# A change to a kernel

A Trainium2 kernel in raw Bass. Each change is traced through the code before it is run; then its result is given, and at the end why.

## The inputs

From the reference program:

~~~python
D_MODEL = 1024
BATCH = 1
SEQ = 256
DEPTH = 2
CTX_LEN = 256
GRID_W = 64
N_BRANCH = 4
BRANCH_W = D_MODEL // 2
RET_HEADS = 4
RET_DH = BRANCH_W // RET_HEADS
RET_CHUNK = 128
SC_KERNEL = 3
CF_KERNEL = 31
ATT_HEADS = 8
ATT_KV_HEADS = 2
ATT_DH = BRANCH_W // ATT_HEADS
ATT_KV_W = ATT_KV_HEADS * ATT_DH
ATT_BLOCK = 128
WINDOW = 128
ROPE_BASE = 10000.0
ROPE_AXIS_FREQS = ATT_DH // 4
EPS = 1e-6
NEG_INF = -1e30
IN_NAMES = ('ret_q', 'ret_k', 'ret_v', 'ret_z',
            'sc_b', 'sc_c', 'sc_x', 'sc_z',
            'cf_glu', 'cf_z',
            'att_q', 'att_k', 'att_v', 'att_z',
            'merge_gates')
IN_SIZES = (BRANCH_W, BRANCH_W, BRANCH_W, BRANCH_W,
            BRANCH_W, BRANCH_W, BRANCH_W, BRANCH_W,
            2 * BRANCH_W, BRANCH_W,
            BRANCH_W, ATT_KV_W, ATT_KV_W, BRANCH_W,
            N_BRANCH * D_MODEL)
IN_TOTAL = sum(IN_SIZES)
N_MIXERS = 2
N_A = (DEPTH + 1) // 2
N_B = DEPTH // 2
D_RNN = D_MODEL
RG_BLOCKS = 4
def setup_inputs(seed=0):
    out = dict(first_inputs(seed))
    for name, value in second_inputs(seed + 1).items():
        if name != "x":
            out[name + "_2"] = value
    return out
def setup_inputs(seed=0):
    import zlib
    import numpy as np
    out = dict(_drawn_inputs(seed))
    spreads = {}
    factors = {'cf_conv_b': 6.894,
     'cf_ln_b': 8.0,
     'att_sink': 8.0,
     'ffn_conv_b_2': 7.082,
     'rg_conv_b_2': 4.303,
     'rg_ba_2': 48.635,
     'rg_bx_2': 22.341,
     'gla_b_alpha_2': 8.0}
    for name, (base, spread) in spreads.items():
        noise = np.random.default_rng([zlib.crc32(name.encode()), seed]).standard_normal(out[name].shape)
        drawn = base * np.exp(spread * noise) if base else spread * noise
        out[name] = jnp.asarray(drawn.astype(out[name].dtype))
    for name, factor in factors.items():
        out[name] = (out[name] * factor).astype(out[name].dtype)
    return out
~~~

## The kernel

This version passes the check below. Parts that the changes do not touch are left out, as marked.

~~~python
from contextlib import ExitStack
import numpy as np
import concourse.bass as bass
from concourse import mybir
F32 = mybir.dt.float32
F32R = mybir.dt.float32r
ACT = mybir.ActivationFunctionType
ALU = mybir.AluOpType
AX_X = mybir.AxisListType.X
P = 128
D = 1024
KT = D // P
S = 256
# ... lines 14 to 29 left out
EPS = 1e-6
# ... lines 31 to 39 left out
LATE_N = S + 2
# ... lines 41 to 57 left out
HALF = P // 2
LATE = len(LEVELS) * HALF
def offsets(sizes):
    at, out = 0, {}
# ... lines 62 to 65 left out
PARAM_AT, N_PARAM = offsets(PARAMS)
TABLE_AT, N_TABLE = offsets(TABLES)
class Steps:
    def __init__(self, sem, known):
        self.sem, self.known, self.n, self.now = sem, known, 0, {}
    def does(self, *names):
        self.n += 1
        for name in names:
            assert name not in self.now, name
            self.now[name] = self.n
        return self.sem, 1
    def did(self, name):
        if name in self.now:
            return self.sem, self.now[name]
        return self.sem, (self.known[name] if self.known is not None else 1)
def program(nc, io, counts):
    ctx = ExitStack()
    with ctx:
# ... lines 84 to 89 left out
        vector = Steps(sem("vector_done"), counts["vector"])
        scalar = Steps(sem("scalar_done"), counts["scalar"])
        def emptied(name):
# ... lines 93 to 109 left out
        params, tables = sbuf("params", N_PARAM), sbuf("tables", N_TABLE)
# ... lines 111 to 120 stand in the diff
                      for w in w_parts)
        def param(name, *dims):
            at, n = PARAM_AT[name]
            ap = params[:, at:at + n]
            if len(dims) == 1:
                return ap.rearrange("p (a b) -> p a b", a=dims[0])
            if len(dims) == 2:
                return ap.rearrange("p (a b c) -> p a b c", a=dims[0], b=dims[1])
            if len(dims) == 3:
                return ap.rearrange("p (a b c d) -> p a b c d", a=dims[0], b=dims[1], c=dims[2])
            return ap
        def table(name):
            at, n = TABLE_AT[name]
# ... lines 134 to 140 left out
        at = TABLE_AT["ahead"][0]
# ... lines 142 to 146 left out
        arena_r = sbuf("arena_r", arena_cols, F32R)
# ... lines 148 to 171 left out
        state = carve(16128, HEADS, 2, P)
# ... lines 173 to 179 stand in the diff
            return (both_lo if lo else both_hi)[:, k, :]
        def parts_of(at):
            return arena_r[:, at:at + BT * 2 * S].rearrange("p (t s) -> p t s", t=BT)
# ... lines 183 to 202 left out
        xc, gel, rr, tt_, ix, a2 = (carve(6168 + 2048 * i, KT, S) for i in range(6))
# ... lines 204 to 212 left out
        head_sums, head_dev, head_inv = (carve(17664 + 8 * i, 8) for i in range(3))
# ... lines 214 to 223 stand in the diff
        stats = sbuf("stats", 4 * S)[:]
        stat, stat2 = stats[:, 0:2 * S], stats[:, 2 * S:4 * S]
        c2_row = sbuf("c2_row", D)[:]
        exps = (act_t[0], act_t[1], stat, stat2)
        small = sbuf("small", 256)
# ... lines 229 to 258 left out
        def x_half(t, h):
            return xT[:, 4 * t + 2 * h:4 * t + 2 * h + 2, S:2 * S]
        def x_tile(t, n):
            return xT[:, 4 * t + n, S:2 * S]
# ... lines 263 to 267 left out
        z_hi, z_lo = (arena_r[:, c:c + P].rearrange("p (t s) -> p t s", t=KT) for c in (2048, 2048 + P))
# ... lines 269 to 275 left out
        def row_sums(t):
# ... lines 277 to 283 stand in the diff
            return small[:, 12 + t:13 + t]
        def x_sums(t):
            return small[:, 14 + 2 * t:16 + 2 * t]
        def x_total(t):
            return small[:, 18 + t:19 + t]
        def x_dev(t):
            return small[:, 20 + t:21 + t]
        def x_inv(t):
            return small[:, 22 + t:23 + t]
        def two(t):
            return t[:].rearrange("p (a s) -> p a s", a=2)
        def pair_tile(k):
            return dve_t[k // 2][:, S * (k % 2):S * (k % 2) + S]
        def bank(name):
            return psum[bank_at[name] % BANKS]
        stream, w_units, unit_of = [], [], {}
# ... lines 300 to 317 left out
        def unit_parts(u):
            n, half, _, _, rows = w_units[u]
# ... lines 320 to 428 left out
        def side_tiles(l):
# ... lines 430 to 432 left out
            first, mid = (2, (1, 3)) if l == 0 else (2 * BT, (1,))
# ... lines 434 to 451 left out
        def _(pe):
            state_ = dict(bank=0, layer=0)
# ... lines 454 to 466 left out
            def keep_clock(n):
                b = state_["bank"]
                if b >= BANKS:
                    pe.wait_ge(*emptied(order[b - BANKS]))
                for _ in range(n):
                    pe.matmul(psum[b % BANKS][:, 0:S], ones, tables[:, 0:S], start=True, stop=True)
# ... lines 473 to 483 left out
            def part(h, s0):
                return lambda k, n: h[:, k, s0:s0 + n]
            def tokens(views):
                return lambda k, n: views[state_["layer"]][:, k, 0:n]
            def three_products(out, ws, k, hi, lo, start, stop):
                pe.matmul(out, ws[0][:, k, :], hi, start=start, stop=False)
                pe.matmul(out, ws[0][:, k, :], lo, start=False, stop=False)
                return pe.matmul(out, ws[1][:, k, :], hi, start=False, stop=stop)
# ... lines 492 to 573 left out
            for l in range(2):
# ... lines 575 to 626 left out
                first, in_ret, in_step = side_tiles(l)
# ... lines 628 to 661 left out
                def ret_out(hd, g):
# ... lines 663 to 669 left out
                    for t in range(ST):
                        rows = out[:, P * t:P * t + P]
# ... lines 672 to 688 left out
                def att_scores(i):
                    g, t, q = att[i]
                    keys = 0 if g == 0 else S
                    for s in range(2):
                        name = f"as {l}.{i}.{s}"
                        rows = slice(64 * s, 64 * s + 64)
# ... lines 695 to 772 left out
            def turn_x(i):
# ... lines 774 to 779 left out
                m.then_inc(*tensor.does(f"filled x turned {i}"))
            def gain_rows(tag):
                pe.wait_ge(*scalar.did(f"row diag {tag}"))
                for i in range(2):
# ... lines 784 to 787 left out
                    m.then_inc(*tensor.does(f"filled gain row {tag}.{i}"))
            def norm_turned(tag, name):
                outs = []
                for t in range(ST):
                    for k in range(KT):
                        if k % 4 == 0:
                            pe.wait_ge(*vector.did(f"x {tag}.{t}.{k // 4}"))
                        if t == 0 and k % 2 == 0:
                            outs.append(open_bank(f"{name} turned {k // 2}"))
# ... lines 797 to 807 stand in the diff
                    if c == len(slabs):
                        slabs.append(take(f"w rgo {c}"))
                        outs.append([open_bank(f"rows {tag}.{c}.{i}") for i in range(ST)])
                    m = pe.matmul(outs[c][t][:, 0:2 * P], xc[:, k, P * t:P * t + P], slabs[c][:, k, :],
                                  start=k == 0, stop=k == KT - 1)
                    if k == KT - 1:
                        m.then_inc(*tensor.does(f"filled rows {tag}.{c}.{t}", *([f"used w rgo {c}"] if t == ST - 1 else [])))
# ... lines 815 to 823 left out
                        products(1, k, t)
# ... lines 825 to 833 stand in the diff
                for group in groups:
# ... lines 835 to 849 left out
            def row_units(name, slabs):
                tiles = [k for at, n in slabs for k in range(at, at + n)]
                return [(f"{name}{i}", tiles[ROW_K * i:ROW_K * i + ROW_K]) for i in range(len(tiles) // ROW_K)]
            def down(l):
                for c in range(2):
# ... lines 855 to 862 stand in the diff
                project_group(todo[:GROUP], S, both_parts(f"n3 {l}"), behind=BEHIND)
# ... lines 864 to 869 stand in the diff
            late = (lambda k, n: g_hi[:, k, :]), (lambda k, n: g_lo[:, k, :])
            pe.wait_ge(*scalar.did("shift hi n2 0"))
            pe.wait_ge(*vector.did("shift lo n2 0"))
            project_group([f"rgx {n}" for n in range(GROUP)], LATE_N, both_parts("x2"), *late, before=last_sum)
            for n in range(GROUP, KT):
                project(f"rgx {n}", LATE_N, *late)
            for h in range(2):
                for nm in ("rga", "rgx2"):
                    slab = "w rga" if nm == "rga" else "w rgx"
                    w = take(slab)
                    for n in range(4 * h, 4 * h + 4):
                        gblk, j = n // 2, n % 2
                        out = open_bank(f"{nm} {n}")
                        for i in range(2):
                            pe.wait_ge(*vector.did(f"xc {2 * gblk + i}"))
# ... lines 885 to 899 left out
            z_bank = open_bank("gla z")
            pe.wait_ge(*scalar.did("z hi"))
            pe.wait_ge(*vector.did("z lo"))
# ... lines 903 to 909 stand in the diff
            project_group(["glaq 0", "glaq 1", "glaq 2"], S, ready, before=z_product, behind=BEHIND)
# ... lines 911 to 919 left out
            def project_rows(kind, c, t):
                name = f"{kind} rows {c}.{t}"
                out = open_bank(name)[:, 0:2 * S]
                for u, ks in row_units(f"{kind} {c}.", BLOCK_SLABS):
# ... lines 924 to 930 stand in the diff
                    if done:
# ... lines 932 to 944 left out
            for n in range(GLA_H * ST):
# ... lines 946 to 952 left out
                for q in range(len(LEVELS)):
                    for h in range(2):
                        c = slice(sl.start + HALF * h, sl.start + HALF * h + HALF)
                        rows = slice(HALF * h, HALF * h + HALF)
# ... lines 957 to 964 left out
                if t == 1:
# ... lines 966 to 972 stand in the diff
                for n in range(2 * hd, 2 * hd + 2):
                    out = open_bank(f"gla turned {n}")
                    for t in range(ST):
                        m = pe.transpose(out[:, P * t:P * t + P], gla_o[:, t, P * n:P * n + P], ident)
                    m.then_inc(*tensor.does(f"filled gla turned {n}"))
# ... lines 978 to 1001 left out
        def _(sp):
# ... lines 1003 to 1032 left out
            for n, (name, src, _) in enumerate(stream):
# ... lines 1034 to 1052 left out
                if name == "w cf_z 0.0":
                    sp.wait_ge(*vector.did(f"expo 0.{HEADS - 1}"))
                    sp.wait_ge(*scalar.did(f"q_dec 0.{HEADS - 1}"))
                    sp.dma_start(shapes, io["c_rows"][:, 0:2 * D]).then_inc(c_rows_landed, 16)
# ... lines 1057 to 1071 left out
            for t in range(ST):
                for h in range(2):
                    sp.wait_ge(*vector.did(f"out row {t}.{h}"))
# ... lines 1075 to 1078 left out
        def _(act):
# ... lines 1080 to 1088 left out
            def split_to(last):
                while fed["n"] <= last:
                    u = fed["n"]
                    act.wait_ge(*landed(w_units[u][0]))
                    if u >= PARTS:
                        act.wait_ge(*tensor.did(f"used unit {u - PARTS}"))
                    src, hi, _ = unit_parts(u)
                    nc.scalar.activation(hi, src, ACT.Copy)\
                        .then_inc(*scalar.does(f"hi {u}"))
                    fed["n"] += 1
            def first_units(tile):
                split_to(unit_of[tile] + PARTS - 1)
            def late_parts(name, src, ready, gain, hi, k):
                act.wait_ge(*ready)
                nc.scalar.activation(hi[:, k, 2:LATE_N], src, ACT.Identity, scale=gain).then_inc(*scalar.does(f"hi {name}.{k}"))
            def shift_high(name, hi, shift):
                nc.scalar.activation(hi[:, :, 0:2], shift.unsqueeze(2).broadcast_to([P, KT, 2]), ACT.Copy)\
                    .then_inc(*scalar.does(f"shift hi {name}"))
            def square_tile(name, n, k, src, ready, read, **kw):
# ... lines 1108 to 1110 left out
                nc.scalar.activation(act_t[k % 4][:, 0:n], src, ACT.Square, **kw).then_inc(*scalar.does(f"sq {name}.{k}"))
            def late_evacuate(name, dst, func=ACT.Identity, also=()):
                act.wait_ge(*vector.did("scaled " + name))
                out = bank(name)
                nc.scalar.activation(dst, out[:, 2:LATE_N], func, bias=late_bias(name))\
                    .then_inc(*scalar.does(*also, f"emptied {name}"))
# ... lines 1117 to 1119 left out
            def square_all(name, n, tiles, src, ready=None, also=None):
                for k in range(tiles):
                    if ready:
                        act.wait_ge(*ready(k))
                    if k >= 4:
                        act.wait_ge(*tensor.did(f"summed {name}.{k - 4}"))
# ... lines 1126 to 1138 left out
            def shift_col(i):
                name = f"shift {i}"
                act.wait_ge(*tensor.did("filled " + name))
                for j in range(2):
                    a = nc.scalar.activation(mod1[0][:, 2 * i + j, :], bank(name)[:, 2 * j:2 * j + 2], ACT.Identity,
                                             bias=param("b_mod", 2)[:, 0, 2 * i + j:2 * i + j + 1])
# ... lines 1145 to 1169 left out
            at = PARAM_AT["decay"][0]
# ... lines 1171 to 1173 left out
            for i in range(6):
                row = c2_row if i >= 4 else c_rows[:, i // 2, :]
                evacuate(f"c row {i}", row[:, 512 * (i % 2):512 * (i % 2) + 512],
                         also=["c rows 1"] if i == 3 else ["c2 row"] if i == 5 else [])
            for l in range(2):
# ... lines 1179 to 1206 left out
                def normed_high(part, g, k):
                    act.wait_ge(*vector.did(f"normed {part}.{k}"))
                    nc.scalar.activation(h_hi[:, k, S * g:S * g + S], normed_at(g, k), ACT.Identity,
                                         bias=mod1[1][:, k, g:g + 1]).then_inc(*scalar.does(f"hi {part}.{k}"))
# ... lines 1211 to 1250 left out
                first, in_ret, in_step = side_tiles(l)
# ... lines 1252 to 1294 left out
                for i in range(len(att) + 1):
                    if i < len(att):
# ... lines 1297 to 1300 left out
                        for s in range(2):
# ... lines 1302 to 1304 left out
                            nc.scalar.activation(exps[o + s][:, 0:n], bank(name)[:, 0:n], ACT.Exp, scale=ATT_SCALE,
                                                 bias=soft_m[:, o + s:o + s + 1], accum_out=soft_s[:, o + s:o + s + 1])\
                                .then_inc(*scalar.does(f"att_e {l}.{i}.{s}", "emptied " + name))
# ... lines 1308 to 1334 left out
                nc.scalar.activation(head_stats[2], head_stats[1], ACT.Sqrt, scale=1.0 / P, bias=eps)\
                    .then_inc(*scalar.does(f"dev gv {l}"))
# ... lines 1337 to 1405 left out
                else:
                    act.wait_ge(*vector.did("fin_gain"))
                    nc.scalar.activation(fin_root, fin_w2, ACT.Sqrt, bias=eps).then_inc(*scalar.does("fin_root"))
# ... lines 1409 to 1429 left out
            def sum_squares(src, ready, scratch, total, name):
                act.wait_ge(*ready)
                nc.scalar.activation(scratch, src, ACT.Square, accum_out=total).then_inc(*scalar.does(name))
            def row_sum(tag, c, t, n=2 * S):
                if c:
# ... lines 1435 to 1445 stand in the diff
                nc.scalar.activation(dst, src, ACT.Sqrt, scale=1.0 / D, bias=bias).then_inc(*scalar.does(name))
            def row_root(tag, t):
                c = last_rows[tag]
# ... lines 1449 to 1457 stand in the diff
                                     scale=gain2[l][:, q, n:n + 1])\
                    .then_inc(*scalar.does(*([f"row diag {tag}"] if n == KT - 1 else [])))
            def gain_out(tag, i):
                evacuate(f"gain row {tag}.{i}", gain_row(tag)[:, 2 * i:2 * i + 2, :], also=[f"gain row {tag}.{i}"])
            def boundary(tag, name, first, gain, factors, shift):
                c = last_rows[tag]
# ... lines 1464 to 1499 stand in the diff
                for i in range(11):
# ... lines 1501 to 1511 left out
                    for j in range(2):
                        n = 2 * i + j
                        act.wait_ge(*vector.did(f"conv ffg {l}.{n}"))
                        if n >= 4:
                            act.wait_ge(*vector.did(f"ff_act {l}.{n - 4}"))
# ... lines 1517 to 1523 left out
                    if l == 0 and i == KT:
                        act.wait_ge(*vector.did("x fin.1.1"))
                        nc.scalar.activation(z_hi, param("gla_z", KT), ACT.Copy).then_inc(*scalar.does("z hi"))
# ... lines 1527 to 1541 left out
                row_root(tag, 0)
                row_sum(tag, 1, 1)
# ... lines 1544 to 1550 stand in the diff
                split_to(min(unit_of["rgx 0"] + PARTS + n, unit_of["rgx 7"]))
                late_evacuate(f"rgx {n}", xb_pad[:, n, RG_K - 1:], also=[f"xb {n}"])
                act.wait_ge(*scalar.did(f"xb {n}"))
                nc.scalar.activation(xc[:, n, :], xb_pad[:, n, 0:S], ACT.Identity, scale=rw[:, 0, n:n + 1],
                                     bias=rb[:, n:n + 1]).then_inc(*scalar.does(f"xc0 {n}"))
# ... lines 1556 to 1589 left out
                high_tile("rg", xc, "rg_y", n)
# ... lines 1591 to 1608 left out
            for hd in range(GLA_H):
                evacuate(f"alpha {hd}", le[:, hd, :], ACT.Abs, [f"le {hd}"], last=False,
                         bias=param("gla_b")[:, hd:hd + 1])
# ... lines 1612 to 1621 left out
            for k in range(KT):
                act.wait_ge(*vector.did(f"lo n2 1.{k}"))
# ... lines 1624 to 1638 left out
            for i in range(2 * PLAIN):
                evacuate(f"glav {i}", gv[:, i % 2, rows_of(i)], also=[f"gv {i}"])
                if i < 3:
                    level_exp(2 * i + 2)
                    level_exp(2 * i + 3)
# ... lines 1644 to 1655 stand in the diff
                if n % 2:
                    evacuate(f"cross {n // 2}", attT[:, n // 2, 0, P:S], also=[f"cross {n // 2}"])
                elif n == 0:
                    split_to(unit_of["glar 0.3"])
# ... lines 1660 to 1665 left out
            for hd in range(GLA_H):
                for t in range(ST):
                    i = ST * hd + t
                    act.wait_ge(*tensor.did(f"filled go {hd}"))
                    if i:
                        act.wait_ge(*scalar.did(f"head sum {i - 1}"))
                    nc.scalar.activation(act_t[t][:, 0:S], bank(f"go {hd}")[:, 256 * t:256 * t + 256], ACT.Square,
                                         accum_out=head_sums[:, i:i + 1]).then_inc(*scalar.does(f"head sum {i}"))
            act.wait_ge(*scalar.did("head sum 7"))
            nc.scalar.activation(head_dev, head_sums, ACT.Sqrt, scale=1.0 / (2 * P), bias=eps).then_inc(*scalar.does("head dev"))
# ... lines 1676 to 1691 left out
        def _(dve):
            def step(ins, *names):
                ins.then_inc(*vector.does(*names))
            def after(name):
                dve.wait_ge(*vector.did(name))
            def filled(name):
                dve.wait_ge(*tensor.did("filled " + name))
            def settled():
                dve.wait_ge(vector.sem, vector.n)
            def inverse(name, n):
                settled()
                dve.wait_ge(*scalar.did(f"dev {name}"))
# ... lines 1704 to 1727 left out
            def shift_low(name, hi, lo, shift):
                dve.wait_ge(*scalar.did(f"shift hi {name}"))
# ... lines 1730 to 1739 left out
            def split_to(last):
                while fed["n"] <= last:
                    u = fed["n"]
                    dve.wait_ge(*scalar.did(f"hi {u}"))
                    if u >= PARTS:
                        dve.wait_ge(*tensor.did(f"used unit {u - PARTS}"))
                    src, hi, lo = unit_parts(u)
                    step(nc.vector.tensor_tensor(lo, src, hi.bitcast(F32), ALU.subtract),
                         f"lo {u}", *(["used " + stream[w_units[u][0]][0]] if w_units[u][3] else []))
                    fed["n"] += 1
            def low_part(name, dst, src, hi):
                dve.wait_ge(*scalar.did("hi " + name))
                step(nc.vector.tensor_tensor(dst, src, hi.bitcast(F32), ALU.subtract), "lo " + name)
# ... lines 1753 to 1801 left out
            def decays():
                at = PARAM_AT["decay"][0]
# ... lines 1804 to 1836 left out
            for l in range(2):
# ... lines 1838 to 2176 left out
                dve.wait_ge(*scalar.did(f"dev gv {l}"))
# ... lines 2178 to 2262 left out
                for n in range(KT):
# ... lines 2264 to 2276 left out
                        mod_blocks(blocks[len(blocks) // 2:] if n % 2 else blocks[:len(blocks) // 2])
# ... lines 2278 to 2292 stand in the diff
                step(nc.vector.tensor_scalar(row_total(t), row_sums(t)[:, 0:1], 1.0 / D, EPS, ALU.mult, ALU.add),
                     *(names if last_rows[tag] == 1 else [f"row part {tag}.{t}"]))
                if last_rows[tag] == 2:
                    dve.wait_ge(*scalar.did(f"row sum {tag}.1.{t}"))
# ... lines 2297 to 2314 stand in the diff
            def x_inverse(tag, t):
                dve.wait_ge(*scalar.did(f"x dev {tag}.{t}"))
                step(nc.vector.reciprocal(x_inv(t), x_dev(t)), f"x inv {tag}.{t}")
                after(f"x inv {tag}.{t}")
            def x_added(tag, t, h):
                step(nc.vector.scalar_tensor_tensor(x_half(t, h), y_rows(t)[:, 2 * h:2 * h + 2, :], row_inv(t),
                                                    x_half(t, h), ALU.mult, ALU.add), f"x {tag}.{t}.{h}")
            def x_scaled(tag, name, t):
                x_inverse(tag, t)
# ... lines 2324 to 2350 stand in the diff
                    step(nc.vector.tensor_tensor(pair_tile(k), pair_tile(k), bank(f"{name} factors")[:, 0:S], ALU.mult),
                         f"full {name}.{k}", *([f"emptied {name} factors"] if k == KT - 1 else []))
                    if k:
                        low(k - 1)
                    if k == 2:
                        split_to(unit_of[first] + 2)
# ... lines 2357 to 2364 stand in the diff
                             f"out row {t}.{h}")
            def ffn(l):
# ... lines 2367 to 2369 left out
                for i in range(11):
# ... lines 2371 to 2389 left out
                    for j in range(2):
# ... lines 2391 to 2393 left out
                        step(nc.vector.tensor_tensor(ff_act[:, n, :], act_t[n % 4][:, S:2 * S], dve_t[n % 4][:, S:2 * S],
# ... lines 2395 to 2401 stand in the diff
                split_to(unit_of[f"down {l}.0.1"])
# ... lines 2403 to 2409 stand in the diff
                    row_stored(tag, 0, t)
# ... lines 2411 to 2419 left out
            dve.wait_ge(*scalar.did("dev n2 0"))
# ... lines 2421 to 2460 left out
                after(f"ix {h}")
                step(nc.vector.tensor_tensor(four(ix, h), four(ix, h), four(tt_, h), ALU.mult), f"u_rg {h}")
# ... lines 2463 to 2469 stand in the diff
                if n < 3:
# ... lines 2471 to 2543 left out
            for n in range(GLA_H * ST):
# ... lines 2545 to 2558 left out
                for h in range(2):
                    rows = slice(HALF * h, HALF * h + HALF)
# ... lines 2561 to 2564 left out
            dve.wait_ge(*scalar.did("head dev"))
            step(nc.vector.reciprocal(head_inv, head_dev), "head inv")
            after("head inv")
            def head_scaled(hd, t):
# ... lines 2569 to 2571 left out
                step(nc.vector.scalar_tensor_tensor(gla_o[:, t, v], bank(f"go {hd}")[:, 256 * t:256 * t + 256],
                                                    head_inv[:, i:i + 1], r_sil[:, t, v], ALU.mult, ALU.mult),
# ... lines 2574 to 2581 stand in the diff
                step(nc.vector.tensor_scalar(gla_o[:, 1, v], bank(f"go {hd}")[:, 256:512], head_inv[:, i:i + 1],
                                             None, ALU.mult), f"scaled head {hd}")
# ... lines 2584 to 2615 left out
def shape_tables():
# ... lines 2617 to 2625 left out
    inv = (np.float32(10000.0) ** (-np.arange(freqs, dtype=np.float32) / np.float32(freqs))).astype(np.float32)
    row, col = (i // 64).astype(np.float32), (i % 64).astype(np.float32)
# ... lines 2628 to 2646 left out
def pack_params(a):
# ... lines 2648 to 2651 left out
    def rows(v):
# ... lines 2653 to 2688 left out
~~~

## The check

Each version is built for the chip and then run in the instruction-level simulator with its race detector on. The run must end, and the outputs must be finite and agree with the reference within bounds. A version can fail by a data race, a semaphore race, a deadlock, NaN or inf, wrong values, a read of memory that it has not written, or a refusal by the build. The simulator fills memory that was never written with NaN and refuses most reads of bytes that still belong to an earlier tile.

## Change 1, to the kernel above

~~~diff
--- before.py
+++ after.py
@@ -111,10 +111,14 @@
         xT = sbuf("xT", KT * 2 * S)[:].rearrange("p (t s) -> p t s", t=KT)
         h_parts = [sbuf(n, KT * (2 * S + 16), F32R)[:].rearrange("p (t s) -> p t s", t=KT) for n in ("h_hi", "h_lo")]
         h_hi, h_lo = (h[:, :, 16:16 + 2 * S] for h in h_parts)
-        g_hi, g_lo = (h[:, :, 14:14 + LATE_N] for h in h_parts)
+        h_flat = [h.rearrange("p t s -> p (t s)") for h in h_parts]
+        in_tiles = [h[:, 0:KT * (S + 16)].rearrange("p (t s) -> p t s", t=KT) for h in h_flat]
+        g_hi, g_lo = (h[:, :, 0:LATE_N] for h in in_tiles)
+        x_hi, x_lo = (h[:, :, 0:S] for h in in_tiles)
+        y_hi, y_lo = (h[:, KT * (S + 16):KT * (2 * S + 16)].rearrange("p (t s) -> p t s", t=KT) for h in h_flat)
         both_hi, both_lo = (h.rearrange("p t s -> p (t s)")[:, 0:KT * 2 * S].rearrange("p (t s) -> p t s", t=KT)
                             for h in h_parts)
-        in_hi, in_lo = (both_hi, h_hi), (both_lo, h_lo)
+        in_hi, in_lo = (both_hi, h_hi, x_hi), (both_lo, h_lo, x_lo)
         w_parts = [sbuf(n, PARTS * KT * P, F32R)[:].rearrange("p (u t n) -> p u t n", u=PARTS, t=KT) for n in ("w_hi", "w_lo")]
         w_hi, w_lo = ([w[:, i] for i in range(PARTS)] for w in w_parts)
         r_hi, r_lo = ([w[:, i].rearrange("p t n -> p (t n)").rearrange("p (k n) -> p k n", k=ROW_K) for i in range(PARTS)]
@@ -173,7 +177,8 @@
         branch = dict(ret=ret_o, sc=s_br, cf=f_br, att=att_o)
         def merged_part(l, lo, k):
             if l:
-                return (h_lo if lo else h_hi)[:, k, S:2 * S]
+                at = (0, 6400)[k // 4] + 2 * S * (k % 4) + S * lo
+                return arena_r[:, at:at + S]
             if k < 6:
                 at = (0, 2304, 6400)[k // 2] + 4 * S * (k % 2) + 2 * S * lo
                 return arena_r[:, at:at + 2 * S]
@@ -214,10 +219,14 @@
         ff_act = carve(4096, FT, S)
         ff_hi, ff_lo = (arena_r[:, c:c + (FT - 2 * KT) * S].rearrange("p (t s) -> p t s", s=S)
                         for c in (9728, 9728 + (FT - 2 * KT) * S))
-        def ff_part(h, n):
+        def ff_part(lo, n):
             if n >= 2 * KT:
-                return (ff_hi if h is h_hi else ff_lo)[:, n - 2 * KT, :]
-            return h[:, n, S:2 * S] if n < KT else h[:, n - KT, 0:S]
+                return (ff_lo if lo else ff_hi)[:, n - 2 * KT, :]
+            return (y_lo if lo else y_hi)[:, n, :] if n < KT else h_flat[lo][:, S * (n - KT):S * (n - KT) + S]
+        def y_part(lo, n):
+            return (y_lo if lo else y_hi)[:, n, :]
+        def x_part(lo, n):
+            return (x_lo if lo else x_hi)[:, n, :]
         work = [sbuf(f"work{i}", 2 * S) for i in range(8)]
         act_t = work[0:4]
         dve_t = work[4:8]
@@ -277,7 +286,6 @@
             return small[:, 4 * t:4 * t + 4]
         def row_total(t):
             return small[:, 8 + t:9 + t]
-        x_bias = small[:, 24:25]
         def row_dev(t):
             return small[:, 10 + t:11 + t]
         def row_inv(t):
@@ -797,11 +805,13 @@
                         m = pe.transpose(outs[k // 2][:, S * (k % 2) + P * t:S * (k % 2) + P * t + P], x_block(t, k), ident)
                         if t and k % 2:
                             m.then_inc(*tensor.does(f"filled {name} turned {k // 2}"))
+                keep_clock(2)
                 out = open_bank(f"{name} factors")
                 for t in range(ST):
                     pe.wait_ge(*vector.did(f"row scale {name}.{t}"))
                     m = pe.matmul(out[:, P * t:P * t + P], ones_pp, row_scale(t), start=True, stop=True)
                 m.then_inc(*tensor.does(f"filled {name} factors"))
+                keep_clock(2)
             def plain_chunks(tag):
                 slabs, outs = [], []
                 def products(c, k, t):
@@ -825,9 +835,9 @@
             def row_products(out, name, i, part, t, k, start, stop):
                 u = unit_of[name] % PARTS
                 rows = slice(P * t, P * t + P)
-                pe.matmul(out, part(h_hi, k)[:, rows], r_hi[u][:, i, :], start=start, stop=False)
-                pe.matmul(out, part(h_hi, k)[:, rows], r_lo[u][:, i, :], start=False, stop=False)
-                return pe.matmul(out, part(h_lo, k)[:, rows], r_hi[u][:, i, :], start=False, stop=stop)
+                pe.matmul(out, part(0, k)[:, rows], r_hi[u][:, i, :], start=start, stop=False)
+                pe.matmul(out, part(0, k)[:, rows], r_lo[u][:, i, :], start=False, stop=False)
+                return pe.matmul(out, part(1, k)[:, rows], r_hi[u][:, i, :], start=False, stop=stop)
             def rows_out(tag, c, groups, part, ready=None, between=None):
                 outs = [open_bank(f"rows {tag}.{c}.{t}") for t in range(ST)]
                 first, last = groups[0][0][1][0], groups[-1][-1][1][-1]
@@ -855,8 +865,6 @@
                     units = row_units(f"down {l}.{c}.", DOWN_SLABS)
                     rows_out(f"ffn {l}", c, [[u] for u in units[:-PARTS]] + [units[-PARTS:]], ff_part,
                              None if c else both_parts(f"ff {l}"))
-            def y_part(h, k):
-                return h[:, k, S:2 * S]
             def ffn(l):
                 norm_turned("gla" if l else "rg", f"n3 {l}")
                 todo = [f"{nm} {l}.{2 * i + j}" for i in range(11) for nm in ("ffg", "ffv") for j in range(2)]
@@ -864,6 +872,7 @@
                 for name in todo[GROUP:]:
                     project(name, S)
                 down(l)
+            state_["layer"] = 2
             def last_sum(k):
                 if k == KT // 2:
                     added_sums("n2 0", S)
@@ -903,7 +912,7 @@
             ready = both_parts("n2 1")
             def z_product(k):
                 ready(k)
-                m = three_products(z_bank[0:16, 0:S], (z_hi, z_lo), k, in_hi[1][:, k, 0:S], in_lo[1][:, k, 0:S],
+                m = three_products(z_bank[0:16, 0:S], (z_hi, z_lo), k, x_hi[:, k, :], x_lo[:, k, :],
                                    k == 0, k == KT - 1)
                 if k == KT - 1:
                     m.then_inc(*tensor.does("filled gla z"))
@@ -924,7 +933,7 @@
                     if t == 0:
                         unit(u)
                     for i, k in enumerate(ks):
-                        m = row_products(out, u, i, lambda h, k: h[:, k, 0:S], t, k, k == 0, k == KT - 1)
+                        m = row_products(out, u, i, x_part, t, k, k == 0, k == KT - 1)
                     done = ["filled " + name] if k == KT - 1 else []
                     if t == ST - 1:
                         done.append(f"used unit {unit_of[u]}")
@@ -966,7 +975,7 @@
                     out = open_bank(f"cross {hd}")
                     pe.matmul(out[:, 0:P], lv[:, 7, S * hd:S * hd + P], lv[:, 7, S * hd + P:S * hd + S],
                               start=True, stop=True).then_inc(*tensor.does(f"filled cross {hd}"))
-                if n in (0, 4):
+                if n in (1, 4):
                     project_rows("glar", 0, n // 4)
             def head_turned(hd):
                 pe.wait_ge(*vector.did(f"gla_y {hd}.{ST - 1}"))
@@ -1435,11 +1444,10 @@
                     act.wait_ge(*scalar.did(f"row sum {tag}.{c - 1}.{t}"))
                 sum_squares(bank(f"rows {tag}.{c}.{t}")[:, 0:n], tensor.did(f"filled rows {tag}.{c}.{t}"),
                             act_t[t][:, 0:n], row_sums(t)[:, c:c + 1], f"row sum {tag}.{c}.{t}")
-            def x_sum(tag, t, h):
+            def x_sum(tag, t):
                 if t:
-                    act.wait_ge(*scalar.did(f"x sum {tag}.{t - 1}.{h}"))
-                sum_squares(x_half(t, h), vector.did(f"x {tag}.{t}.{h}"), two(act_t[2 + h]), x_sums(t)[:, h:h + 1],
-                            f"x sum {tag}.{t}.{h}")
+                    act.wait_ge(*scalar.did(f"x sum {tag}.0"))
+                sum_squares(x_half(t, 0), vector.did(f"x {tag}.{t}.0"), two(act_t[2]), x_sums(t)[:, 0:1], f"x sum {tag}.{t}")
             def root(dst, src, bias, ready, name):
                 for r in ready:
                     act.wait_ge(*r)
@@ -1449,9 +1457,8 @@
                 root(row_dev(t), row_sums(t)[:, c:c + 1], row_total(t),
                      (scalar.did(f"row sum {tag}.{c}.{t}"), vector.did(f"row total {tag}.{t}")), f"row dev {tag}.{t}")
             def x_root(tag, t):
-                root(x_dev(t), x_sums(t)[:, 1:2], x_bias if t else x_total(t),
-                     (scalar.did(f"x sum {tag}.{t}.1"), vector.did(f"x bias {tag}" if t else f"x total {tag}.{t}")),
-                     f"x dev {tag}.{t}")
+                root(x_dev(t), x_sums(t)[:, 0:1], x_total(t),
+                     (scalar.did(f"x sum {tag}.{t}"), vector.did(f"x total {tag}.{t}")), f"x dev {tag}.{t}")
             def gain_diag(tag, n):
                 l, q = gain_of[tag]
                 nc.scalar.activation(row_diag[:, P * n:P * n + P], ident, ACT.Identity,
@@ -1464,36 +1471,32 @@
                 row_sum(tag, c, 0)
                 row_root(tag, 0)
                 split_to(unit_of[first])
-                x_sum(tag, 0, 0)
+                x_sum(tag, 0)
                 split_to(unit_of[first] + 1)
-                x_sum(tag, 0, 1)
-                x_root(tag, 0)
+                split_to(unit_of[first] + 2)
                 row_sum(tag, c, 1)
                 row_root(tag, 1)
+                x_root(tag, 0)
                 gain_out(gain, 0)
-                x_sum(tag, 1, 0)
-                act.wait_ge(*scalar.did(f"x sum {tag}.0.1"))
-                sum_squares(x_tile(1, 2), vector.did(f"x {tag}.1.1"), act_t[3][:, 0:S], x_sums(1)[:, 1:2], f"x sum {tag}.1.1")
-                split_to(unit_of[first] + 2)
-                x_root(tag, 1)
+                gain_out(gain, 1)
+                x_sum(tag, 1)
                 def with_gain(k):
                     act.wait_ge(*tensor.did(f"filled {name} turned {k // 2}"))
                     nc.scalar.activation(pair_tile(k), bank(f"{name} turned {k // 2}")[:, S * (k % 2):S * (k % 2) + S],
                                          ACT.Identity, scale=factors[:, k:k + 1])\
                         .then_inc(*scalar.does(f"raw {name}.{k}", *([f"emptied {name} turned {k // 2}"] if k % 2 else [])))
                 with_gain(0)
+                x_root(tag, 1)
                 with_gain(1)
                 for k in range(KT):
                     if k + 2 < KT:
                         with_gain(k + 2)
                     act.wait_ge(*vector.did(f"full {name}.{k}"))
-                    nc.scalar.activation(h_hi[:, k, 0:S], pair_tile(k), ACT.Identity, bias=shift[:, k:k + 1])\
+                    nc.scalar.activation(x_hi[:, k, :], pair_tile(k), ACT.Identity, bias=shift[:, k:k + 1])\
                         .then_inc(*scalar.does(f"hi {name}.{k}"))
-                    if k == 0:
-                        gain_out(gain, 1)
             def high_tile(tag, src, ready, n):
                 act.wait_ge(*vector.did(f"{ready} {n}"))
-                nc.scalar.activation(h_hi[:, n, S:2 * S], src[:, n, :], ACT.Copy).then_inc(*scalar.does(f"hi {tag}.{n}"))
+                nc.scalar.activation(y_hi[:, n, :], src[:, n, :], ACT.Copy).then_inc(*scalar.does(f"hi {tag}.{n}"))
             def ffn(l):
                 fw, fb = param("ff_w", 2, FF_K), param("ff_b", 2)
                 m = 0
@@ -1544,7 +1547,7 @@
                 row_root(tag, 1)
             def ff_high(l, n):
                 act.wait_ge(*vector.did(f"ff_act {l}.{n}"))
-                nc.scalar.activation(ff_part(h_hi, n), ff_act[:, n, :], ACT.Copy).then_inc(*scalar.does(f"hi ff {l}.{n}"))
+                nc.scalar.activation(ff_part(0, n), ff_act[:, n, :], ACT.Copy).then_inc(*scalar.does(f"hi ff {l}.{n}"))
             rw, rb = param("rg_w", RG_K), param("rg_b")
             act.wait_ge(*vector.did("xb z"))
             for n in range(KT):
@@ -1644,12 +1647,12 @@
                 split_to(unit_of[f"glav 0.{i}"])
             for t in range(ST):
                 evacuate(f"glav rows 0.{t}", gv[:, t, 2 * S:4 * S], also=[f"gv {2 * PLAIN + t}"])
-                split_to(unit_of["glar 0.0"] + t)
+                split_to(unit_of["glar 0.2"] + t)
             def r_out(c, t):
                 evacuate(f"glar rows {c}.{t}", r_sil[:, t, 2 * S * c:2 * S * c + 2 * S], ACT.Silu, [f"r_sil {c}.{t}"])
             def turned_high(n):
                 act.wait_ge(*tensor.did(f"filled gla turned {n}"))
-                nc.scalar.activation(h_hi[:, n, S:2 * S], bank(f"gla turned {n}")[:, 0:S], ACT.Identity,
+                nc.scalar.activation(y_hi[:, n, :], bank(f"gla turned {n}")[:, 0:S], ACT.Identity,
                                      scale=param("gla_g")[:, n % 2:n % 2 + 1]).then_inc(*scalar.does(f"hi gla.{n}"))
             for n in range(GLA_H * ST):
                 gain_diag("ffn 1", n)
@@ -2278,15 +2281,17 @@
                     if n > 1:
                         add_out(n - 1)
                 out_low(KT - 1)
-            def row_stored(tag, c, t):
-                dve.wait_ge(*scalar.did(f"row sum {tag}.{c}.{t}"))
+            def row_stored(tag, c, t, summed=True):
+                filled(f"rows {tag}.{c}.{t}")
+                if summed:
+                    dve.wait_ge(*scalar.did(f"row sum {tag}.{c}.{t}"))
                 if c == 0 and t == 0:
                     dve.wait_ge(*scalar.did(f"gain row {tag}.1"))
                 at, n = (c, 1) if tag == "rg" and c < PLAIN else (2 * c - 2 if tag == "rg" else 2 * c, 2)
                 step(nc.vector.tensor_tensor(y_rows(t)[:, at:at + n, :],
                                              bank(f"rows {tag}.{c}.{t}")[:, 0:S * n].rearrange("p (a s) -> p a s", a=n),
                                              gain_row(tag)[:, at:at + n, :], ALU.mult),
-                     f"row stored {tag}.{c}.{t}", f"emptied rows {tag}.{c}.{t}")
+                     f"row stored {tag}.{c}.{t}", *([f"emptied rows {tag}.{c}.{t}"] if summed else []))
             def row_totalled(tag, t):
                 dve.wait_ge(*scalar.did(f"row sum {tag}.0.{t}"))
                 names = [f"row total {tag}.{t}"]
@@ -2297,18 +2302,17 @@
                     after(f"row part {tag}.{t}")
                     step(nc.vector.scalar_tensor_tensor(row_total(t), row_sums(t)[:, 1:2], 1.0 / D, row_total(t),
                                                         ALU.mult, ALU.add), *names)
-            def row_inverse(tag, t):
+            def row_inverse(tag, t, c):
                 dve.wait_ge(*scalar.did(f"row dev {tag}.{t}"))
-                step(nc.vector.reciprocal(row_inv(t), row_dev(t)), f"row inv {tag}.{t}")
+                after(f"row stored {tag}.{c}.{t}")
+                step(nc.vector.reciprocal(row_inv(t), row_dev(t)), f"row inv {tag}.{t}", f"emptied rows {tag}.{c}.{t}")
                 after(f"row inv {tag}.{t}")
-            def x_parted(tag, t):
-                dve.wait_ge(*scalar.did(f"x sum {tag}.{t}.0"))
-                step(nc.vector.tensor_scalar(x_total(t), x_sums(t)[:, 0:1], 1.0 / D, EPS, ALU.mult, ALU.add),
-                     f"x total {tag}.{t}")
-            def x_biased(tag):
-                after(f"x total {tag}.1")
-                step(nc.vector.tensor_tensor_reduce(act_t[3][:, S:2 * S], x_tile(1, 3), x_tile(1, 3), 1.0 / D, x_total(1),
-                                                    ALU.mult, ALU.add, x_bias), f"x bias {tag}")
+            def x_summed(tag, t):
+                after(f"x {tag}.{t}.1")
+                if t:
+                    after(f"x total {tag}.0")
+                step(nc.vector.tensor_tensor_reduce(two(act_t[3]), x_half(t, 1), x_half(t, 1), 1.0 / D, EPS,
+                                                    ALU.mult, ALU.add, x_total(t)), f"x total {tag}.{t}")
             def x_totalled(tag, t, last):
                 dve.wait_ge(*scalar.did(last))
                 step(nc.vector.tensor_reduce(x_total(t), x_sums(t), AX_X, ALU.add), f"x total {tag}.{t}")
@@ -2324,27 +2328,24 @@
                 step(nc.vector.tensor_scalar(row_scale(t), ident, x_inv(t), None, ALU.mult), f"row scale {name}.{t}")
             def boundary(tag, name, l, q, first):
                 c = last_rows[tag]
-                row_stored(tag, c, 0)
-                row_inverse(tag, 0)
+                row_stored(tag, c, 0, False)
+                row_inverse(tag, 0, c)
                 x_added(tag, 0, 0)
                 x_added(tag, 0, 1)
-                split_to(unit_of[first])
-                x_parted(tag, 0)
+                x_summed(tag, 0)
                 split_to(unit_of[first] + 1)
-                row_stored(tag, c, 1)
-                row_inverse(tag, 1)
+                row_stored(tag, c, 1, False)
+                row_inverse(tag, 1, c)
                 x_added(tag, 1, 0)
                 x_added(tag, 1, 1)
-                x_parted(tag, 1)
-                after(f"x {tag}.1.1")
-                x_biased(tag)
+                x_summed(tag, 1)
                 x_scaled(tag, name, 0)
                 x_scaled(tag, name, 1)
                 shift = mod2[l][:, 12 * q:12 * q + KT]
                 def low(k):
                     dve.wait_ge(*scalar.did(f"hi {name}.{k}"))
-                    step(nc.vector.scalar_tensor_tensor(h_lo[:, k, 0:S], pair_tile(k), shift[:, k:k + 1],
-                                                        h_hi[:, k, 0:S].bitcast(F32), ALU.add, ALU.subtract), f"lo {name}.{k}")
+                    step(nc.vector.scalar_tensor_tensor(x_lo[:, k, :], pair_tile(k), shift[:, k:k + 1],
+                                                        x_hi[:, k, :].bitcast(F32), ALU.add, ALU.subtract), f"lo {name}.{k}")
                 filled(f"{name} factors")
                 for k in range(KT):
                     dve.wait_ge(*scalar.did(f"raw {name}.{k}"))
@@ -2357,8 +2358,8 @@
                 low(KT - 1)
             def row_norm(tag):
                 for t in range(ST):
-                    row_stored(tag, 1, t)
-                    row_inverse(tag, t)
+                    row_stored(tag, 1, t, False)
+                    row_inverse(tag, t, 1)
                     for h in range(2):
                         part = y_rows(t)[:, 2 * h:2 * h + 2, :]
                         step(nc.vector.scalar_tensor_tensor(part, part, row_inv(t), x_half(t, h), ALU.mult, ALU.add),
@@ -2395,7 +2396,7 @@
                                                      ALU.mult), f"ff_act {l}.{n}")
                     for n in (2 * i - 2, 2 * i - 1):
                         if 0 <= n < KT or n >= 2 * KT:
-                            low_part(f"ff {l}.{n}", ff_part(h_lo, n), ff_act[:, n, :], ff_part(h_hi, n))
+                            low_part(f"ff {l}.{n}", ff_part(1, n), ff_act[:, n, :], ff_part(0, n))
                     if l == 0 and i == KT + 1:
                         dve.wait_ge(*scalar.did("z hi"))
                         step(nc.vector.tensor_tensor(z_lo, param("gla_z", KT), z_hi.bitcast(F32), ALU.subtract), "z lo")
@@ -2403,7 +2404,7 @@
                 for n in (*range(FT - 2, FT), *range(KT, 2 * KT)):
                     if n == KT:
                         split_to(unit_of[f"down {l}.0.3"])
-                    low_part(f"ff {l}.{n}", ff_part(h_lo, n), ff_act[:, n, :], ff_part(h_hi, n))
+                    low_part(f"ff {l}.{n}", ff_part(1, n), ff_act[:, n, :], ff_part(0, n))
                 tag = f"ffn {l}"
                 split_to(unit_of[f"down {l}.1.2"])
                 for t in range(ST):
@@ -2463,7 +2464,7 @@
             late_scale("rgg 1")
             dve.wait_ge(*tensor.did(f"filled rgx2 {KT - 1}"))
             def rg_low(k):
-                low_part(f"rg.{k}", h_lo[:, k, S:2 * S], xc[:, k, :], h_hi[:, k, S:2 * S])
+                low_part(f"rg.{k}", y_lo[:, k, :], xc[:, k, :], y_hi[:, k, :])
             for n in range(KT + 1):
                 if n + 2 < KT:
                     late_scale(f"rgg {n + 2}")
@@ -2574,8 +2575,8 @@
                      f"gla_y {hd}.{t}", *([f"emptied go {hd}"] if t == (ST - 1 if hd < 2 else 0) else []))
             def turned_low(n):
                 dve.wait_ge(*scalar.did(f"hi gla.{n}"))
-                step(nc.vector.scalar_tensor_tensor(h_lo[:, n, S:2 * S], bank(f"gla turned {n}")[:, 0:S],
-                                                    param("gla_g")[:, n % 2:n % 2 + 1], h_hi[:, n, S:2 * S].bitcast(F32),
+                step(nc.vector.scalar_tensor_tensor(y_lo[:, n, :], bank(f"gla turned {n}")[:, 0:S],
+                                                    param("gla_g")[:, n % 2:n % 2 + 1], y_hi[:, n, :].bitcast(F32),
                                                     ALU.mult, ALU.subtract), f"lo gla.{n}", f"emptied gla turned {n}")
             def scaled_early(hd):
                 i, v = ST * hd + 1, slice(256 * hd, 256 * hd + 256)
~~~

### Trace

1. Hunks in order.
- 111: `h_flat` has 8·528 = 4224 columns. `in_tiles` is 0:2176 as 8 tiles of 272. `g_*` is columns 0:258 of each tile, `x_*` columns 0:256, `y_*` flat 2176:4224. `in_hi` and `in_lo` gain index 2.
- 173: `merged_part` for l=1 moves to `arena_r`, 0:2048 and 6400:8448.
- 214: `ff_part` takes a 0/1 flag; tiles 0–7 in `y_*`, 8–15 in `h_flat` 0:2048. `y_part` and `x_part` are new.
- 277: `x_bias` removed.
- 797: `keep_clock(2)` before and after the "factors" bank.
- 825, 855, 864: `part(0/1, k)`; PE's own `y_part` removed; `state_["layer"] = 2`.
- 903, 924: z product and `project_rows` read `x_*`.
- 966: `project_rows("glar", 0, n // 4)` at n in (1, 4).
- 1435, 1449: ScalarE `x_sum` covers half 0 only; `x_root` reads `x_sums(t)[:, 0:1]` with bias `x_total(t)`.
- 1464: ScalarE `boundary` reordered; writes go to `x_hi`, `y_hi`.
- 1544, 1644: `ff_part(0, n)`; `split_to(unit_of["glar 0.2"] + t)`; `turned_high` writes `y_hi`.
- 2278: `row_stored` gains `filled(...)` and a `summed` flag; with `False` the wait on "row sum" is skipped and "emptied rows" is not signalled.
- 2297: `row_inverse` signals "emptied rows"; `x_summed` replaces `x_parted` and `x_biased`.
- 2324, 2357: VectorE `boundary` and `row_norm` call `row_stored(..., False)`.
- 2395, 2403, 2463, 2574: low parts go to `ff_part(1, n)` and `y_lo`.

2. Layout. Tile 7 of `g` ends at 7·272+258 = 2162, below 2176. `y` holds 4224−2176 = 2048 = 8·256 columns. `ff_part` for n=8 is 0:256 and for n=15 is 1792:2048. These lie over `x` tiles 0–7 and never over `y`. VectorE writes the low halves of n=8..15 only in the tail loop `(*range(FT - 2, FT), *range(KT, 2 * KT))`, each behind `scalar.did("hi " + name)`. ScalarE's call sites of `ff_high` are left out. All slices stay in bounds, and no allocation grows.

3. Index 2. `tokens(views)` reads `views[state_["layer"]][:, k, 0:n]`. With layer 2 that is `x_hi[:, k, 0:256]`, which `boundary` now writes under "hi {name}.{k}" and "lo {name}.{k}". Writer and reader moved together. The `rgx` projections pass `late` explicitly and read `g_*`. The lines that read and overwrite the `arena_r` ranges of `merged_part` are left out, so hunk 173 gets no finding.

4. The "rows" bank, ScalarE side. `row_sum(tag, c, t)` calls `sum_squares(bank(f"rows {tag}.{c}.{t}")[:, 0:n], tensor.did(f"filled rows {tag}.{c}.{t}"), ...)`. Its waits are "row sum {c-1}.{t}" on its own semaphore and the PE's "filled rows". It then reads columns 0:512 of the bank by default on all 128 partitions. It is the first call in ScalarE's `boundary`: `row_sum(tag, c, 0)`.

5. The same bank, VectorE side. Before the change, `row_stored` began with `dve.wait_ge(*scalar.did(f"row sum {tag}.{c}.{t}"))`, so its read of the bank began after ScalarE's read had completed. After the change, `row_stored(tag, c, 0, False)` waits on `filled(f"rows {tag}.{c}.{t}")` and nothing else when c ≠ 0. For tag "rg" `row_totalled` shows a case `last_rows[tag] == 2`; `row_norm` passes c=1. The "gain row" wait applies only to c=0, t=0, and it concerns another bank. The `tensor_tensor` reads `bank(...)[:, 0:S * n]`, 512 columns for n=2.

6. Does any other wait order the two reads? For t=0 both engines are released by the same PE increment, "filled rows {tag}.{c}.0". Earlier VectorE waits on ScalarE, as in `row_totalled`, name "row sum {tag}.0.{t}" or "{tag}.1.{t}", that is, chunks before the last one c. For t=1 VectorE has passed "row dev {tag}.0" and the "hi" waits of `split_to(unit_of[first] + 1)`. In ScalarE's new order all of these come before `row_sum(tag, c, 1)`, so they cover nothing. In the other direction, `row_sum` has no wait on "row stored". The ScalarE read and the VectorE read of one bank, same quadrants and same columns, are unordered.

7. Is read against read a fault? The Trainium skill, "PSUM — Partial Sum Buffer", states that two engines on the same bank × quadrant at once raise `PSUM_COLLISION`. It counts a ScalarE read against a VectorE read, and says colliding readers mostly get wrong data. Its rule is to guard by bank × quadrant with a semaphore. The removed wait was that guard. This is a PSUM bank conflict, and it recurs at each `boundary` and in `row_norm`, for t=0 and t=1.

8. Release of the bank. "emptied rows" now rides on the reciprocal in `row_inverse`, behind "row dev" and `after("row stored ...")`. "row dev" follows "row sum {c}.{t}" through `root`'s waits. PE's next write to the bank therefore follows both reads, and the hazard in step 6 stays between the two readers. The name is signalled once per bank on these paths, so the assert in `does` holds.

9. Statistics. `x_total(t)` is the seed `EPS` plus the sum over half 1 scaled by 1/D. `x_root` computes sqrt(half-0 sum / D + `x_total`), which covers all 1024 elements. `x_summed` waits on "x {tag}.{t}.1", and for t=1 on "x total {tag}.0", which orders the two writes of `act_t[3]`. ScalarE's scratch is `act_t[2]`, ordered by "x sum {tag}.0". The seed changes from an AP to the constant `EPS`; the Trainium skill does not say which forms `tensor_tensor_reduce` takes.

10. Wait cycles in `boundary`. VectorE: row stored 0, "row dev 0", x 0.0, x 0.1, total 0, "hi" first+1, row stored 1, "row dev 1", x 1.*, total 1, "x dev 0", "x dev 1", "factors", "raw k". ScalarE: row root 0, x sum 0 (needs x 0.0), splits, row root 1, x root 0 (needs total 0), `gain_out` 0 and 1, x sum 1 (needs x 1.0), `with_gain(0)`, x root 1. `with_gain(0)` needs "turned 0", which PE fills at t=1, k=1 after "x {tag}.1.0"; that needs only "row dev 1", already signalled. The position of PE's `gain_rows` call is left out. The printed lines form no cycle.

11. `keep_clock(2)`. It waits on `emptied(order[b - BANKS])` for the next bank to be opened, then writes it with `start=True`. The first call targets the bank that "factors" opens next and repeats that wait. The second targets the next projection's bank; with 8 banks and five opened in `norm_turned`, its previous owner precedes the "turned" banks, so it does not wait on `with_gain`. The real matmul's `start=True` overwrites the filler columns.

12. The glar units. ScalarE now splits up to "glar 0.2"+t, each unit u behind "used unit u−PARTS". PE's `project_rows("glar", 0, 0)` moves from n=0 to n=1; n // 4 is still 0. The value of PARTS and the unit numbering are left out, so no cycle can be shown.

13. Weighing. Layout, statistics and bank release close on printed lines. A refusal of the constant seed or a cycle at the glar units is possible but not shown. The unordered ScalarE and VectorE reads of the "rows" bank follow from printed lines on every schedule, and both start on one increment at the first `boundary`. The forecast is a PSUM bank conflict, counted as a data race.

Verdict before the run: it fails with a data race (chance of passing: 22 in 100).

### Result

The version failed with a data race.

~~~text
PsumBankConflict: PSUM bank conflict (core 0): Activation READ(bank3) and the earlier DVE READ(bank3) both use PSUM bank 3, partitions 0-31, and nothing orders them: the earlier instruction is DVE instruction #1822 and engine Activation is only synchronized with DVE instructions through #1813.
Prior Instruction I-20108 : DVE TensorTensor wait:S[tensor_done]>=513 out=[dt.float32@arena_set+512:[[18816, 128], [1, 512]]] in=[dt.float32@bank3_set:[[512, 128], [1, 512]], dt.float32@xT_set+1024:[[4096, 128], [512, 2], [1, 256]]] op=AluOpType.mult  update:S[vector_done]++1
Current Instruction I-15042 : ACT Activation wait:S[tensor_done]>=513 out=[dt.float32@work0_set:[[512, 128], [1, 512]], dt.float32@small_set+2:[[256, 128], [1, 1]]] in=[dt.float32@bank3_set:[[512, 128], [1, 512]], 0, 1, 0] func=ActivationFunctionType.Square  update:S[scalar_done]++1
~~~

## Trying a fix

Steps 4 to 7 found it. Both instructions wait only for `tensor_done` ≥ 513 and read bank3; `work0` and `small_set+2` are tile 0, chunk 2 of "rg". The repair restores the "row sum" wait in `row_stored` for every caller, covering `row_norm` too.

~~~diff
--- before.py
+++ after.py
@@ -2284,6 +2284,5 @@
             def row_stored(tag, c, t, summed=True):
                 filled(f"rows {tag}.{c}.{t}")
-                if summed:
-                    dve.wait_ge(*scalar.did(f"row sum {tag}.{c}.{t}"))
+                dve.wait_ge(*scalar.did(f"row sum {tag}.{c}.{t}"))
                 if c == 0 and t == 0:
                     dve.wait_ge(*scalar.did(f"gain row {tag}.1"))
~~~

VectorE's read now starts after ScalarE's read has ended, at each `boundary` and in `row_norm`. The wait adds no cycle: `row_inverse` already waits for "row dev", which follows "row sum", and ScalarE needs no "row stored" before it. `summed` still moves "emptied rows" to the reciprocal. What remains is a second fault behind this one, in the left-out lines around the `arena_r` ranges, the reuse of `act_t[3]` or the glar units. Chance of passing: 77 in 100.

The patched version passed the check.

The run confirms that the restored "row sum" wait is enough for the build and the simulator; the patched version was not run on a chip. It cures the fault at `boundary` and `row_norm`, and gives up the overlap of the `Square` with the `tensor_tensor`. "emptied rows" still rides on the reciprocal. `filled(...)` in `row_stored` is now redundant, since "row sum" already follows "filled rows". The second fault that the try allowed for did not appear in the run.

## Why change 1 failed

The rule comes from the Trainium skill, "PSUM — Partial Sum Buffer": two engines must not use one bank × quadrant at once, reads against reads included. Before the change, the unconditional "row sum" wait in `row_stored` kept VectorE's read behind ScalarE's.

The same page says a chip raises `PSUM_COLLISION` and colliding readers mostly get wrong data (not run on a chip here).

The trace in hindsight. Steps 5 to 7 decided it: the dropped "row sum" wait, one shared PE increment, and the read-against-read rule.

Step 5 left open whether "rg" ends at c=2; the offsets in the message fit that case. Step 11 rested on the left-out `BANKS` and `open_bank`. The recurrence at t=1 and in `row_norm` (step 7) was not shown by a run.

The trace named no second fault. The patched version keeps the `arena_r` move (step 3), the bank release on the reciprocal (step 8), the constant `EPS` seed (step 9), the new `boundary` order (step 10), `keep_clock(2)` and the glar splits (step 12). Its pass closes those doubts for the build and the simulator only.

To carry over. When a change removes a wait between two engines, check whether both access the same PSUM bank × quadrant, reads included. If they do, some wait or chain of waits must still order the two accesses, even where no data passes between them. Two readers released by the same PE increment are not ordered by it.
